# A change to a kernel

A Trainium2 kernel in Tile. Each change is traced through the code before it is run; then its result is given, and at the end why.

## The inputs

From the reference program:

~~~python
D_MODEL = 1024
BATCH = 1
SEQ = 512
DEPTH = 1
GRID_W = 64
CTX_LEN = 256
CONV_DIM = D_MODEL
CONV_WIDTH = 31
MLSTM_HEADS = 4
MLSTM_DIM = 2 * D_MODEL
MLSTM_HEAD_DIM = MLSTM_DIM // MLSTM_HEADS
QK_CONV_WIDTH = 5
CHUNK = 128
D_FF = 4 * D_MODEL
N_MOD = 6
EPS = 1e-6
M_INIT = -1e30
IN_SIZES = (CONV_DIM, CONV_DIM, MLSTM_DIM, MLSTM_DIM, MLSTM_DIM, MLSTM_DIM, 4 * MLSTM_HEADS, D_MODEL, D_MODEL)
IN_DIM = sum(IN_SIZES)
IN_SPLITS = tuple(sum(IN_SIZES[:i + 1]) for i in range(len(IN_SIZES) - 1))
kernel_name = 'hybrid_conformer_mlstm_prefix_dit'
_first_inputs = setup_inputs
_narrow_inputs = setup_inputs
~~~

The reference program's inputs, by name, type and shape:

~~~text
x: float32 [1, 512, 1024]
c: float32 [1, 1024]
ctx: float32 [1, 256, 1024]
c_ctx: float32 [1024]
w_mod: float32 [1, 1024, 6144]
b_mod: float32 [1, 6144]
norm1_g: float32 [1, 1024]
w_in: float32 [1, 1024, 12304]
mlstm_gate_b: float32 [1, 16]
qk_conv_w: float32 [1, 5, 4096]
conv_dw_w: float32 [1, 31, 1024]
conv_ln_g: float32 [1, 1024]
conv_ln_b: float32 [1, 1024]
w_conv_out: float32 [1, 1024, 1024]
mlstm_norm_g: float32 [1, 2048]
w_mlstm_out: float32 [1, 2048, 1024]
w_out: float32 [1, 1024, 1024]
norm2_g: float32 [1, 1024]
w_ff1: float32 [1, 1024, 4096]
w_ff2: float32 [1, 4096, 1024]
final_g: float32 [1024]
~~~

## The kernel

This version passes the check below. Parts that the changes do not touch are left out, as marked.

~~~python
from collections import deque
from contextlib import ExitStack
import concourse.bass as bass
from concourse import mybir
from concourse._compat import with_exitstack
from concourse.masks import make_identity
F32 = mybir.dt.float32
F32R = mybir.dt.float32r
AF = mybir.ActivationFunctionType
ALU = mybir.AluOpType
P = 128
D = 1024
KT = D // P
T = 512
C = 256
TOK = C + T
NT = T // P
H = 4
HD = 512
FF = 4096
NFF = FF // P
NS = 6
NX = 3
NE = 3
NWM = 4
LOWP = 800
EPS = 1e-6
NEG = -1e30
KS = HD ** -0.5
O_BM = 0
O_G1 = O_BM + 48
O_G2 = O_G1 + KT
O_LG = O_G2 + KT
O_LB = O_LG + KT
O_MG = O_LB + KT
O_GB = O_MG + 16
O_QK = O_GB + 1
O_DW = O_QK + 32 * 5
NCOL = O_DW + KT * 31
@with_exitstack
def block(ctx, tc, a, out):
    nc = tc.nc
    mm = nc.tensor.matmul
    cst = ctx.enter_context(tc.tile_pool(name="cst", bufs=1))
    wp = ctx.enter_context(tc.tile_pool(name="wp", bufs=4))
    hp = ctx.enter_context(tc.tile_pool(name="hp", bufs=8))
    dr = ctx.enter_context(tc.tile_pool(name="dr", bufs=1, space=bass.MemoryType.DRAM))
    col = cst.tile([P, NCOL], F32, name="col")
    ident = cst.tile([P, P], F32, name="ident")
    make_identity(nc, ident)
    ones = cst.tile([P, P], F32, name="ones")
    nc.gpsimd.memset(ones, 1.0)
    nhalf = cst.tile([P, 8], F32, name="nhalf")
    nc.gpsimd.memset(nhalf, -0.5)
    epsc = cst.tile([P, 1], F32, name="epsc")
    nc.gpsimd.memset(epsc, EPS)
    modc = cst.tile([P, 6, KT], F32, name="modc")
    affc = cst.tile([P, KT], F32, name="affc")
    zm = cst.tile([P, 8, 64], F32, name="zm")
    lns = [cst.tile([P, T], F32, name=f"lns{i}") for i in range(2)]
    def ccol(o, n=1):
        return col[:, o:o + n]
    def rstd_(dst, ms, n):
        nc.gpsimd.tensor_scalar(out=dst, in0=ms, scalar1=1.0, scalar2=EPS, op0=ALU.mult, op1=ALU.add)
        nc.gpsimd.tensor_tensor(out=dst, in0=dst, in1=nhalf[:, :n], op=ALU.pow)
    def rstd2(sq):
        nc.gpsimd.tensor_scalar(out=sq[:, 2:3], in0=sq[:, 0:1], scalar1=sq[:, 1:2], scalar2=EPS, op0=ALU.add, op1=ALU.add)
        nc.gpsimd.tensor_tensor(out=sq[:, 3:4], in0=sq[:, 2:3], in1=nhalf[:, :1], op=ALU.pow)
    def wraw(nm="wraw"):
        return wp.tile([P, D], F32, tag="wraw", name=nm, bufs=3)
    wlast = [None]
    mlast = [None]
    def wpiece(src, shape, scale=None, pin=lambda e, f: f()):
        k, n = shape
        raw = wraw()
        hi = wp.tile([P, D], F32R, tag="whi", name="whi")
        lo = wp.tile([P, D], F32R, tag="wlo", name="wlo")
        s = slice(0, k * n)
        nc.sync.dma_start(out=raw[:, s], in_=src)
        if scale is not None:
            nc.vector.tensor_tensor(out=raw, in0=raw, in1=scale, op=ALU.mult)
        pin("act", lambda: nc.scalar.copy(out=hi[:, s], in_=raw[:, s]))
        wlast[0] = pin("dve", lambda: nc.vector.tensor_tensor(out=lo[:, s], in0=raw[:, s], in1=hi[:, s].bitcast(F32),
                                                              op=ALU.subtract))
        return (hi[:, s].rearrange("p (k n) -> p k n", k=k), lo[:, s].rearrange("p (k n) -> p k n", k=k))
    def mm3(dst, l, r, start, stop):
        mm(dst, lhsT=l[0], rhs=r[0], start=start, stop=False)
        mm(dst, lhsT=l[0], rhs=r[1], start=False, stop=False)
        mlast[0] = mm(dst, lhsT=l[1], rhs=r[0], start=False, stop=stop)
    def split(hi, lo, src):
        nc.scalar.copy(out=hi, in_=src)
        return nc.vector.tensor_tensor(out=lo, in0=src, in1=hi.bitcast(F32), op=ALU.subtract)
    hT = [hp.tile([P, 2, TOK], F32R, tag="h", name=f"hT{k}") for k in range(KT)]
    def hsl(k, lo_, n):
        return hT[k][:, 0, lo_:lo_ + n], hT[k][:, 1, lo_:lo_ + n]
    def projT(dst, w, base, width):
        o = 0
        while o < width:
            n = min(512, width - o)
            for k in range(KT):
                mm3(dst[:, o:o + n], (w[0][:, k, :], w[1][:, k, :]), hsl(k, base + o, n), k == 0, k == KT - 1)
            o += n
    def projN(dsts, w, kp, base):
        for t, dst in enumerate(dsts):
            for kk in range(2):
                k = 2 * kp + kk
                mm3(dst, hsl(k, base + t * P, P), (w[0][:, kk, :], w[1][:, kk, :]), k == 0, k == KT - 1)
    cdr = dr.tile([KT, P, T], F32, name="cdr")
    hd = dr.tile([16, P, T], F32, name="hd")
    Hd = dr.tile([64, TOK], F32, name="Hd")
    sd = dr.tile([NS + NX + NE, P, T], F32, name="sd")
    queue = deque()
    def pump(n):
        while n > 0 and queue:
            queue.popleft()()
            n -= 1
    with ExitStack() as hs:
        hq2 = hs.enter_context(tc.tile_pool(name="hq2", bufs=2))
        hqa = hs.enter_context(tc.tile_pool(name="hqa", bufs=1))
        hq = hs.enter_context(tc.tile_pool(name="hq", bufs=1))
        p0s = ExitStack()
        p0 = p0s.enter_context(tc.tile_pool(name="p0", bufs=1))
        p0b = p0s.enter_context(tc.tile_pool(name="p0b", bufs=2))
        ps = ctx.enter_context(tc.tile_pool(name="ps", bufs=4, space=bass.MemoryType.PSUM))
        def bank(nm):
            return ps.tile([P, 512], F32, tag="b", name=nm, bufs=4)
        def bank_a(nm):
            return ps.tile([P, 512], F32, tag="a", name=nm, bufs=4)
        def crow(src, nm):
            r_ = p0.tile([P, D], F32, name=nm)
            nc.sync.dma_start(out=r_[0:1, :], in_=src)
            for n in range(2):
                nn = slice(n * 512, (n + 1) * 512)
                pc = bank("pcr")
                mm(pc, lhsT=ones[0:1, :], rhs=r_[0:1, nn], start=True, stop=True)
                slu = nc.scalar.activation(out=r_[:, nn], in_=pc, func=AF.Silu)
            return r_, slu
        pins = {}
        def pin(e, f):
            if e in pins:
                with tc.issue_after(pins[e].ins):
                    pins[e] = f()
            else:
                pins[e] = f()
            return pins[e]
        cL, pins["act"] = crow(a["c"][0:1, :], "cL")
        ssq = p0.tile([P, 6], F32, name="ssq")
        rs = p0.tile([P, 6], F32, name="rs")
        def xload(t):
            xt = p0.tile([P, D], F32, name=f"xt{t}")
            src = a["ctx"][t * P:(t + 1) * P, :] if t < 2 else a["x"][(t - 2) * P:(t - 1) * P, :]
            nc.sync.dma_start(out=xt, in_=src)
            return xt
        def xstat(t, xt, dve=False):
            junk = p0.tile([P, D], F32, tag=f"jnk{int(dve)}", name="junk")
            acc = ssq[:, t:t + 1]
            if dve:
                pin("dve", lambda: nc.vector.scalar_tensor_tensor(out=junk, in0=xt, scalar=1.0 / D, in1=xt, op0=ALU.mult,
                                                                  op1=ALU.mult, accum_out=acc))
            else:
                pin("act", lambda: nc.scalar.activation(out=junk, in_=xt, func=AF.Square, scale=1.0 / 32.0, accum_out=acc))
            rstd_(rs[:, t:t + 1], ssq[:, t:t + 1], 1)
        def xscale(t, xt, n):
            return nc.vector.tensor_scalar(out=xt[:, :n], in0=xt[:, :n], scalar1=rs[:, t:t + 1], scalar2=None,
                                           op0=ALU.mult)
        m1 = p0.tile([P, 2, KT, 2], F32, name="m1")
        def modload(j, parts=(1, 0)):
            r = {}
            for s in parts:
                raw = p0.tile([P, D], F32, tag="wm", name="wm", bufs=NWM)
                nc.sync.dma_start(out=raw, in_=a["wmt"][s, j])
                r[s] = raw
            return r
        def moddot1(j, c, cv, raw, s):
            return nc.vector.scalar_tensor_tensor(out=raw, in0=raw, scalar=1.0, in1=cv, op0=ALU.mult, op1=ALU.mult,
                                                  accum_out=m1[:, c, j, s:s + 1])
        def moddot(j, c, cv, raws=None):
            raws = raws or modload(j)
            for s in (1, 0):
                moddot1(j, c, cv, raws[s], s)
            modaff(j, c)
        def modaff(j, c):
            for s in (1, 0):
                nc.vector.tensor_scalar(out=m1[:, c, j, s:s + 1], in0=m1[:, c, j, s:s + 1],
                                        scalar1=ccol(O_BM + s * KT + j), scalar2=None, op0=ALU.add)
            return nc.vector.tensor_scalar(out=m1[:, c, j, 1:2], in0=m1[:, c, j, 1:2], scalar1=1.0,
                                           scalar2=ccol(O_G1 + j), op0=ALU.add, op1=ALU.mult)
        def hmake(j, c, pt, tl, o, p=lambda e, f: f()):
            n = len(tl) * P
            for i, xt in enumerate(tl):
                p("pe", lambda: nc.tensor.transpose(pt[:, i * P:(i + 1) * P], xt[:, j * P:(j + 1) * P], ident))
            hf = p0b.tile([P, T], F32, tag="hf", name="hf")
            hi, lo = hT[j][:, 0, o:o + n], hT[j][:, 1, o:o + n]
            p("act", lambda: nc.scalar.activation(out=hf[:, :n], in_=pt[:, :n], func=AF.Identity,
                                                  scale=m1[:, c, j, 1:2], bias=m1[:, c, j, 0:1]))
            p("act", lambda: nc.scalar.copy(out=hi, in_=hf[:, :n]))
            p("dve", lambda: nc.vector.tensor_tensor(out=lo, in0=hf[:, :n], in1=hi.bitcast(F32), op=ALU.subtract))
        xl = [xload(t + 2) for t in range(NT)]
        nc.sync.dma_start(out=col, in_=a["col"])
        raw0 = modload(0)
        for t in range(NT):
            xstat(t + 2, xl[t], t % 2 == 1)
        for t in range(NT - 1):
            pin("dve", lambda: xscale(t + 2, xl[t], 3 * P))
        pin("dve", lambda: moddot1(0, 0, cL, raw0[1], 1))
        pin("dve", lambda: xscale(NT + 1, xl[NT - 1], 3 * P))
        pin("dve", lambda: moddot1(0, 0, cL, raw0[0], 0))
        pin("dve", lambda: modaff(0, 0))
        sacc = [(bank_a if i < 4 else bank)("sacc") for i in range(NS)]
        off = lambda e, f: f()
        def products(j, w, rng):
            for i in rng:
                mm3(sacc[i], (w[0][:, i, :], w[1][:, i, :]), hsl(j, C, T), j == 0, j == KT - 1)
            pins["pe"] = mlast[0]
        def xrest(t):
            x_ = xl[t][:, 3 * P:]
            pin("act", lambda: nc.scalar.activation(out=x_, in_=x_, func=AF.Copy, scale=rs[:, t + 2:t + 3]))
        wn = wpiece(a["was"][0], (NS, P), pin=pin)
        hmake(0, 0, bank("pt"), xl, C, pin)
        for j in range(KT):
            w = wn
            if j < KT - 1:
                wn = wpiece(a["was"][j + 1], (NS, P), pin=off if j else pin)
                moddot(j + 1, 0, cL)
            if j == 0:
# ... lines 226 to 228 left out
            if j < KT - 1:
                hmake(j + 1, 0, bank("pt"), xl, C, (lambda e, f: pin(e, f) if e == "pe" else f()) if j else pin)
            if j == 0:
                xrest(2)
                xrest(3)
            products(j, w, range(NS // 2, NS))
        xc = [xload(t) for t in range(2)]
        for t in range(2):
            junk = p0.tile([P, D], F32, tag="jnk0", name="junk")
            nc.scalar.activation(out=junk, in_=xc[t], func=AF.Square, scale=1.0 / 32.0, accum_out=ssq[:, t:t + 1])
            rstd_(rs[:, t:t + 1], ssq[:, t:t + 1], 1)
            xscale(t, xc[t], D)
        cC, _ = crow(a["cc"][0:1, :], "cC")
        for i in range(NS):
            so = p0b.tile([P, T], F32, tag="hf", name="so")
            nc.scalar.activation(out=so, in_=sacc[i], func=AF.Sigmoid)
            nc.sync.dma_start(out=sd[i], in_=so)
        side = deque()
        def tick():
            if side:
                side.popleft()()
        def ctxpart(j):
            moddot(j, 1, cC)
            hmake(j, 1, bank("ptc"), xc, 0)
        for j in range(KT):
            side.append(lambda j=j: ctxpart(j))
        pools = {}
        def gates():
            with tc.tile_pool(name="p1", bufs=1) as p1:
                w = wpiece(a["wg"], (KT, P))
                Gc, Gl = bank_a("Gc"), bank_a("Gl")
                projT(Gc, w, 0, C)
                projT(Gl, w, C, T)
                msk = p1.tile([64, TOK], F32, name="msk")
                nc.sync.dma_start(out=msk, in_=a["msk"])
                one64 = p1.tile([64, TOK], F32, name="one64")
                nc.gpsimd.memset(one64, 1.0)
                Gs = p1.tile([P, TOK], F32, name="Gs")
                for r in range(4):
                    R = slice(32 * r, 32 * r + 32)
                    st = slice(None, None, -1) if r % 2 else slice(None)
                    gb = col[R, O_GB:O_GB + 1]
                    nc.scalar.activation(out=Gs[R, 0:C][:, st], in_=Gc[R, 0:C], func=AF.Identity, bias=gb)
                    nc.scalar.activation(out=Gs[R, C:TOK][:, st], in_=Gl[R, :], func=AF.Identity, bias=gb)
                zi = p1.tile([64, TOK], F32, name="zi")
                nc.scalar.copy(out=zi, in_=Gs[64:128, :])
                zf = Gs[0:64, :]
                L = p1.tile([64, TOK], F32, name="L")
                nc.vector.scalar_tensor_tensor(out=L, in0=zf, scalar=-1.0, in1=zf, op0=ALU.mult, op1=ALU.min)
                nc.scalar.activation(out=L, in_=L, func=AF.Exp)
                nc.scalar.activation(out=L, in_=L, func=AF.Ln, bias=ones[0:64, 0:1])
                nc.vector.scalar_tensor_tensor(out=L, in0=zf, scalar=0.0, in1=L, op0=ALU.min, op1=ALU.subtract)
                LM = p1.tile([64, TOK], F32, name="LM")
                nc.vector.tensor_tensor(out=LM, in0=L, in1=msk, op=ALU.mult)
                Fr = p1.tile([64, TOK], F32, name="Fr")
                Qp = p1.tile([64, TOK + 2], F32, name="Qp")
                Mx = p1.tile([64, TOK], F32, name="Mx")
                nc.gpsimd.memset(Qp, 0.0)
                nc.vector.tensor_tensor_scan(out=Mx, data0=L, data1=zi, initial=NEG, op0=ALU.add, op1=ALU.max)
                nc.vector.tensor_tensor_scan(out=Fr, data0=one64, data1=LM, initial=0.0, op0=ALU.mult, op1=ALU.add)
                nc.vector.tensor_tensor(out=LM, in0=L, in1=LM, op=ALU.subtract)
                nc.vector.tensor_tensor_scan(out=Qp[:, 1:TOK + 1][:, ::-1], data0=one64, data1=LM[:, ::-1],
                                             initial=0.0, op0=ALU.mult, op1=ALU.add)
                nc.vector.tensor_tensor(out=zi, in0=zi, in1=Fr, op=ALU.subtract)
                Hs = p1.tile([64, TOK], F32, name="Hs")
                Z = p1.tile([64, 2, T], F32, name="Z")
# ... lines 295 to 299 left out
                def finish():
                    pz = bank("pz")
                    for i in range(8):
                        nc.tensor.transpose(pz[:, i * 64:(i + 1) * 64], Z[:, i // 4, (i % 4) * P:(i % 4 + 1) * P],
                                            ident[0:64, 0:64])
                    nc.scalar.copy(out=zm.rearrange("p a b -> p (a b)"), in_=pz)
                return finish, p1
        def qk_tile(h, i, which, hi, lo):
            f = (16 if which == "k" else 0) + 4 * h + i
            w = wpiece(a["wqk"][f], (KT, P))
            raw = hq2.tile([P, 774], F32, tag="craw", name="craw")
            acc = hq2.tile([P, 770], F32, tag="cacc", name="cacc")
# ... lines 312 to 337 left out
        def glu_steps(j):
            up = hq2.tile([P, 8, 94], F32, tag="up", name="up")
            u = up[:, :, 15:79]
            def step(s):
                w = wpiece(a["wglu"][s, j], (KT, P))
                pg = bank("pg")
                projT(pg, w, C, T)
                pv = pg.rearrange("p (r c) -> p r c", r=8)
                if s:
                    nc.gpsimd.memset(up[:, :, 0:15], 0.0)
                    nc.gpsimd.memset(up[:, :, 79:94], 0.0)
                    nc.scalar.activation(out=u, in_=pv, func=AF.Sigmoid)
                else:
                    nc.vector.tensor_tensor(out=u, in0=pv, in1=u, op=ALU.mult)
                    conv31(j, up)
                tick()
            return [lambda: step(1), lambda: step(0)]
        def glu_tile(j):
            for st in glu_steps(j):
                st()
        def conv31(j, up):
            acc = hqa.tile([P, T], F32, tag="ca", name="ca", bufs=2)
            accv = acc.rearrange("p (r c) -> p r c", r=8)
            def tap(d):
                w_ = ccol(O_DW + 31 * j + d)
                if d == 0:
                    nc.scalar.activation(out=accv, in_=up[:, :, 0:64], func=AF.Copy, scale=w_)
                else:
                    nc.vector.scalar_tensor_tensor(out=accv, in0=up[:, :, d:d + 64], scalar=w_, in1=accv,
                                                   op0=ALU.mult, op1=ALU.add)
# ... lines 368 to 371 left out
        ln = {"m0": hqa.tile([P, T], F32, name="lnm0"), "s1": lns[0], "s2": lns[1]}
        def lnstat(j, acc, sq):
            if j == 0:
                pm0 = bank("pm0")
# ... lines 376 to 386 left out
        def lnfinish():
            mu, rv = ln["s1"], ln["s2"]
            p1_, p2_ = bank("ps1"), bank("ps2")
            mm(p1_, lhsT=ones, rhs=ln["s1"], start=True, stop=True)
            mm(p2_, lhsT=ones, rhs=ln["s2"], start=True, stop=True)
            nc.scalar.activation(out=mu, in_=p1_, func=AF.Copy, scale=1.0 / D)
            sq = hq2.tile([P, T], F32, tag="cacc", name="sq")
            nc.scalar.activation(out=sq, in_=mu, func=AF.Square)
            nc.vector.scalar_tensor_tensor(out=rv, in0=p2_, scalar=1.0 / D, in1=sq, op0=ALU.mult, op1=ALU.subtract)
            nc.vector.tensor_scalar(out=rv, in0=rv, scalar1=0.0, scalar2=None, op0=ALU.max)
            nc.scalar.activation(out=rv, in_=rv, func=AF.Sqrt, bias=epsc)
            nc.vector.reciprocal(out=rv, in_=rv)
        def ab_early(i):
            w = wpiece(a["wab"][i - NS], (KT, P))
            pg = bank("pab")
            projT(pg, w, C, T)
            so = hq2.tile([P, T], F32, tag="cacc", name="so")
            nc.scalar.activation(out=so, in_=pg, func=AF.Sigmoid)
            nc.sync.dma_start(out=sd[i], in_=so)
            tick()
        def k_proj(h):
            khi = pools["kv"].tile([P, 4, TOK], F32R, tag="kvh", name="khi")
            klo = pools["kv"].tile([P, 4, TOK], F32R, tag="kvl", name="klo")
            for i in range(4):
                qk_tile(h, i, "k", khi, klo)
            return khi, klo
        def q_proj(h):
            qhi = hq.tile([P, 4, T], F32R, tag="qh", name="qhi")
            qlo = hq.tile([P, 4, T], F32R, tag="ql", name="qlo")
            for i in range(4):
                qk_tile(h, i, "q", qhi, qlo)
            return qhi, qlo
        def p5_steps(h):
            sg = hq.tile([P, NT, HD], F32, tag="sg", name="sg")
            acc = []
            def step(kp):
                if kp == 0:
                    acc.extend(bank("p5") for _ in range(NT))
                projN(acc, wpiece(a["wp5"][h, kp], (2, HD)), kp, C)
                if kp == 3:
                    for t in range(NT):
                        nc.scalar.copy(out=sg[:, t, :], in_=acc[t])
            return sg, deque([lambda kp=kp: step(kp) for kp in range(4)])
        def attend(h, he, he2, khi, klo, qhi, qlo, more, mid):
            sg, p5 = p5_steps(h)
            def scores(t):
                sp = bank_a("spc"), bank_a("spl")
                tt = slice(t * P, (t + 1) * P)
                for x_, (o, n) in enumerate(((0, C), (C, T))):
                    for i in range(4):
                        mm3(sp[x_][:, :n], (qhi[:, i, tt], qlo[:, i, tt]),
                            (khi[:, i, o:o + n], klo[:, i, o:o + n]), i == 0, i == 3)
                return sp
# ... lines 440 to 443 left out
            for t in range(NT):
# ... lines 445 to 454 left out
                den = he2.tile([P, 4], F32, tag="den", name="den")
                E = []
                for d in range(2):
                    r = 32 * d + 4 * t + h
                    e = pools["E"].tile([P, TOK], F32, tag=f"E{d}", name=f"E{d}")
                    if d == 0:
                        nc.sync.dma_start(out=e[:, :dg + P], in_=Hd[r:r + 1, :dg + P].to_broadcast([P, dg + P]))
                    else:
                        nc.sync.dma_start(out=e[:, :C], in_=Hd[r:r + 1, T:TOK].to_broadcast([P, C]))
                        nc.sync.dma_start(out=e[:, dg:], in_=Hd[r:r + 1, t * P:T].to_broadcast([P, TOK - dg]))
                    sgn = 1 - 2 * d
                    nc.gpsimd.affine_select(out=e[:, dg:dg + P], in_=e[:, dg:dg + P], pattern=[[-sgn, P]],
                                            compare_op=ALU.is_ge, fill=NEG, base=0, channel_multiplier=sgn)
                    for o, n in ((0, dg + P),) if d == 0 else rng[1]:
                        nc.scalar.activation(out=e[:, o:o + n], in_=e[:, o:o + n], func=AF.Exp, bias=zm[:, t, r:r + 1])
                    for n_, (o, n) in enumerate(rng[d]):
                        nc.vector.scalar_tensor_tensor(out=e[:, o:o + n], in0=sp[n_][:, o - C * n_:o - C * n_ + n], scalar=KS,
                                                       in1=e[:, o:o + n], op0=ALU.mult, op1=ALU.mult,
                                                       accum_out=den[:, 2 * d + n_:2 * d + n_ + 1])
                    E.append(e)
                nc.vector.tensor_tensor(out=den[:, 0:3:2], in0=den[:, 0:3:2], in1=den[:, 1:4:2], op=ALU.add)
                dn = he2.tile([P, 2], F32, tag="dn", name="dn")
                nc.vector.scalar_tensor_tensor(out=dn, in0=den[:, 0:3:2], scalar=-1.0, in1=den[:, 0:3:2],
                                               op0=ALU.mult, op1=ALU.max)
                r = 4 * t + h
                nc.vector.tensor_tensor(out=dn, in0=dn, in1=zm[:, 4 + t, r:r + 33:32], op=ALU.max)
                nc.vector.reciprocal(out=dn, in_=dn)
                pm_ = he.tile([P, TOK], F32, tag="pm_", name="pm_")
                nc.vector.tensor_scalar(out=pm_[:, :dg + P], in0=E[0][:, :dg + P], scalar1=dn[:, 0:1],
                                        scalar2=None, op0=ALU.mult)
                for o, n in ((0, C), (dg, P)):
                    nc.vector.scalar_tensor_tensor(out=pm_[:, o:o + n], in0=E[1][:, o:o + n], scalar=dn[:, 1:2],
                                                   in1=pm_[:, o:o + n], op0=ALU.mult, op1=ALU.add)
                if t < NT - 1:
                    nc.vector.tensor_scalar(out=pm_[:, dg + P:], in0=E[1][:, dg + P:], scalar1=dn[:, 1:2],
                                            scalar2=None, op0=ALU.mult)
                if t < 2:
                    pth = he.tile([P, 6, P], F32R, tag=f"pth{t}", name="pth")
                    ptl = he.tile([P, 6, P], F32R, tag=f"ptl{t}", name="ptl")
                else:
                    if t == 2:
                        pth2 = hq.tile([P, 2, 6, P], F32R, tag="qh", name="pth2")
                        ptl2 = hq.tile([P, 2, 6, P], F32R, tag="ql", name="ptl2")
                    pth, ptl = pth2[:, t - 2], ptl2[:, t - 2]
                for hf in range(2):
                    tp = bank("tp")
                    for j in range(3):
                        jj = 3 * hf + j
                        nc.tensor.transpose(tp[:, j * P:(j + 1) * P], pm_[:, jj * P:(jj + 1) * P], ident)
                    js = slice(3 * hf, 3 * hf + 3)
                    split(pth[:, js, :], ptl[:, js, :], tp[:, :384].rearrange("p (j t) -> p j t", j=3))
                Ps.append((pth, ptl))
            pump(9)
            nc.scalar.activation(out=sg, in_=sg, func=AF.Sigmoid)
            vhi = pools["kv"].tile([P, 6, HD], F32R, tag="kvh", name="vhi")
            vlo = pools["kv"].tile([P, 6, HD], F32R, tag="kvl", name="vlo")
            pv = [(bank_a if j < 2 else bank)("pv") for j in range(6)]
            for kp in range(4):
                projN(pv, wpiece(a["wv"][h, kp], (2, HD)), kp, 0)
            for j in range(6):
                split(vhi[:, j, :], vlo[:, j, :], pv[j])
            def store(t, hm):
                st = he.tile([P, HD], F32, tag="st", name="st")
                nc.vector.transpose(out=st, in_=hm)
                for i in range(4):
                    nc.sync.dma_start(
                        out=hd[4 * h:4 * h + 4, :, t * P + 32 * i:t * P + 32 * i + 32].rearrange(
                            "k (b r) c -> r (k b) c", r=32),
                        in_=st[32 * i:32 * i + 32, :].rearrange("r (b c) -> r b c", c=32))
            for t in range(NT):
                po = bank("po")
                for j in range(6):
                    mm3(po, (Ps[t][0][:, j, :], Ps[t][1][:, j, :]), (vhi[:, j, :], vlo[:, j, :]), j == 0, j == 5)
                hm = he2.tile([P, HD], F32, tag="hm", name="hm")
                sq = he2.tile([P, 2], F32, tag="sq", name="sq")
                nc.scalar.activation(out=hm, in_=po, func=AF.Square, scale=HD ** -0.5, accum_out=sq[:, 0:1])
                rstd_(sq[:, 1:2], sq[:, 0:1], 1)
                nc.vector.scalar_tensor_tensor(out=hm, in0=po, scalar=sq[:, 1:2], in1=sg[:, t, :],
                                               op0=ALU.mult, op1=ALU.mult)
                store(t, hm)
                if mid and t == 1:
                    mid()
            pump(9)
        glu_tile(0)
        for i in range(NS, NS + NX):
            ab_early(i)
        qh = q_proj(0)
        while side:
            tick()
        p0s.close()
        pools["kv"] = hs.enter_context(tc.tile_pool(name="kvp", bufs=1))
        fin, _ = gates()
        kh = k_proj(0)
        fin()
        he = hs.enter_context(tc.tile_pool(name="he", bufs=1))
        he2 = hs.enter_context(tc.tile_pool(name="he2", bufs=2))
        pools["E"] = hs.enter_context(tc.tile_pool(name="heE", bufs=2))
        def lnend():
            pump(9)
            lnfinish()
        for h in range(H):
            if h:
                kh = k_proj(h)
                if h == H - 1:
                    glu_tile(7)
                qh = q_proj(h)
            if h < H - 1:
                attend(h, he, he2, *kh, *qh, lambda: glu_steps(2 * h + 1), None)
            else:
                attend(h, he, he2, *kh, *qh,
                              lambda: [lambda i=i: ab_early(i) for i in range(NS + NX, NS + NX + NE)], lnend)
            if h < H - 1:
                glu_tile(2 * h + 2)
    with ExitStack() as fs:
        ma = fs.enter_context(tc.tile_pool(name="ma", bufs=1))
        mp = fs.enter_context(tc.tile_pool(name="mp", bufs=16))
        m1p = fs.enter_context(tc.tile_pool(name="m1p", bufs=1))
        m2p = fs.enter_context(tc.tile_pool(name="m2p", bufs=3))
        m3p = fs.enter_context(tc.tile_pool(name="m3p", bufs=1))
        def big(shape, dt, nm):
            return ma.tile(shape, dt, tag="big", name=nm)
        def m4(shape, dt, nm):
            return mp.tile(shape, dt, tag="m", name=nm, bufs=8)
        def s2(nm, dt=F32):
            return mp.tile([P, T], dt, tag="s", name=nm, bufs=16)
        def h6(shape, dt, nm):
            return hp.tile(shape, dt, tag="h", name=nm)
        def t2(nm, n=T):
            return m2p.tile([P, n], F32, tag="t2", name=nm)
        cvb = big([P, KT, T], F32, "cv")
        cv = [cvb[:, j, :] for j in range(KT)]
        for j in range(KT):
            nc.sync.dma_start(out=cv[j], in_=cdr[j])
        cB = m3p.tile([P, D], F32, tag="r1", name="cB")
        nc.sync.dma_start(out=cB, in_=a["c"][0:1, :].to_broadcast([P, D]))
        nc.scalar.activation(out=cB, in_=cB, func=AF.Silu)
        mods = deque((ch, j) for ch in (2, 3, 4, 5) for j in range(KT))
        mraw = deque()
        def modfetch():
            if mods:
                ch, j = mods.popleft()
                raw = wp.tile([P, D], F32, tag="wm", name="wmt", bufs=2)
                nc.gpsimd.dma_start(out=raw, in_=a["wmt"][ch, j])
                mraw.append((ch, j, raw))
        def mod(after=None):
            if not mraw:
                return
            ch, j, raw = mraw.popleft()
            with tc.issue_after((after or wlast[0]).ins):
                nc.vector.scalar_tensor_tensor(out=raw, in0=raw, scalar=1.0, in1=cB, op0=ALU.mult, op1=ALU.mult,
                                               accum_out=modc[:, ch, j:j + 1])
            if j == KT - 1:
                nc.vector.tensor_tensor(out=modc[:, ch, :], in0=modc[:, ch, :], in1=ccol(O_BM + ch * KT, KT),
                                        op=ALU.add)
            modfetch()
        modfetch()
        modfetch()
        for j in range(KT):
            nc.vector.tensor_tensor(out=cv[j], in0=cv[j], in1=lns[0], op=ALU.subtract)
            nc.vector.tensor_tensor(out=cv[j], in0=cv[j], in1=lns[1], op=ALU.mult)
            lsilu = nc.scalar.activation(out=cv[j], in_=cv[j], func=AF.Silu, scale=ccol(O_LG + j), bias=ccol(O_LB + j))
        sig = [s2(f"sig{i}") for i in range(16)]
        for i in range(NS + NX + NE):
            nc.sync.dma_start(out=sig[i], in_=sd[i])
        def ab_tile(i):
            w = wpiece(a["wab"][i - NS], (KT, P))
            pg = bank("pab")
            projT(pg, w, C, T)
            with tc.issue_after(lsilu.ins):
                nc.scalar.activation(out=sig[i], in_=pg, func=AF.Sigmoid)
        for i in range(NS + NX + NE, 16):
            ab_tile(i)
            mod()
        act = []
        for j in range(KT):
            aj = m4([P, 2, T], F32R, "act")
            split(aj[:, 0, :], aj[:, 1, :], cv[j])
            act.append(aj)
        hm_ = []
        def hmload(k):
            if k == 0:
                hb = big([P, KT, 2, T], F32R, "hmT")
                hm_.extend(hb[:, i, :, :] for i in range(KT))
            if k >= KT:
                hm_.append(h6([P, 2, T], F32R, "hmT"))
            raw = t2("hraw")
            nc.sync.dma_start(out=raw, in_=hd[k])
            nc.scalar.activation(out=hm_[k][:, 0, :], in_=raw, func=AF.Copy, scale=ccol(O_MG + k))
            nc.vector.scalar_tensor_tensor(out=hm_[k][:, 1, :], in0=raw, scalar=ccol(O_MG + k),
                                           in1=hm_[k][:, 0, :].bitcast(F32), op0=ALU.mult, op1=ALU.subtract)
        for k in range(16):
            queue.append(lambda k=k: hmload(k))
        def row(src, r_, after=None):
            pr = bank("pr")
            with tc.issue_after((after or mlast[0]).ins):
                nc.tensor.transpose(pr[0:KT, 0:P], src, ident)
            t_ = t2("rowt", P)
            nc.scalar.copy(out=t_[0:KT, :], in_=pr[0:KT, 0:P])
            rd = dr.tile([KT, P], F32, name="rowd")
            nc.sync.dma_start(out=rd, in_=t_[0:KT, :])
            nc.sync.dma_start(out=r_, in_=rd.rearrange("j p -> (j p)")[None, :].to_broadcast([P, D]))
            return r_
        for j in range(KT):
# ... lines 658 to 662 left out
            pump(2)
            mod()
        ga1 = row(modc[:, 2, :], m1p.tile([P, D], F32, tag="r2", name="ga1"))
        yT = []
        ws = []
        for j in range(KT):
            pc = bank("pym")
            for s in range(2):
# ... lines 671 to 674 left out
                if s == 0:
                    mod()
            if j == KT - 1:
                ws = [wpiece(a["wo"][k], (1, D), ga1) for k in range(2)]
            y_ = sig[KT + j]
            nc.vector.tensor_tensor(out=y_, in0=pc, in1=y_, op=ALU.mult)
            nc.vector.tensor_tensor(out=y_, in0=y_, in1=sig[j], op=ALU.add)
            yt = m4([P, 2, T], F32R, "yT")
            split(yt[:, 0, :], yt[:, 1, :], y_)
            yT.append(yt)
            mod()
            if j == 6:
                nc.vector.tensor_scalar(out=affc, in0=modc[:, 4, :], scalar1=1.0, scalar2=None, op0=ALU.add)
                nc.vector.tensor_tensor(out=affc, in0=affc, in1=ccol(O_G2, KT), op=ALU.mult)
        x1 = []
        for t in range(NT):
            x_ = h6([P, D], F32, "x1")
            nc.sync.dma_start(out=x_, in_=a["x"][t * P:(t + 1) * P, :])
            x1.append(x_)
        aff2 = row(affc, h6([P, D], F32, "aff2"))
        sh2 = row(modc[:, 3, :], h6([P, D], F32, "sh2"))
        po = [(bank_a if i < 4 else bank)("pwo") for i in range(8)]
        NP1 = 5
        for k in range(KT):
            if k >= 2:
                ws.append(wpiece(a["wo"][k], (1, D), ga1))
            w = ws[k]
            if k < NP1:
                for t in range(NT):
                    tt = slice(t * P, (t + 1) * P)
                    for n in range(2):
                        nn = slice(n * 512, (n + 1) * 512)
                        mm3(po[2 * t + n], (yT[k][:, 0, tt], yT[k][:, 1, tt]), (w[0][:, 0, nn], w[1][:, 0, nn]),
                            k == 0, False)
        def w1first(i):
            raw = wraw()
            nc.sync.dma_start(out=raw, in_=a["w1"][i])
            hl = [[], []]
            for n in range(2):
                nn = slice(n * 512, (n + 1) * 512)
                hi, lo = s2("w1h", F32R), s2("w1l", F32R)
                split(hi, lo, raw[:, nn])
                for p_, x_ in ((0, hi), (1, lo)):
                    hl[p_] += [x_[:, k * P:(k + 1) * P] for k in range(4)]
            return hl
        w1 = [w1first(i) for i in range(4)]
        h2T = big([P, 2, KT, T], F32R, "h2T")
        sqs = [m2p.tile([P, 4], F32, name=f"ss{t}", bufs=1) for t in range(NT)]
        xhs = {}
        tlast = [None]
        def last_part(t):
            tt = slice(t * P, (t + 1) * P)
            for n in range(2):
                nn = slice(n * 512, (n + 1) * 512)
                for k in range(NP1, KT):
                    w = ws[k]
                    mm3(po[2 * t + n], (yT[k][:, 0, tt], yT[k][:, 1, tt]), (w[0][:, 0, nn], w[1][:, 0, nn]),
                        False, k == KT - 1)
                nc.vector.tensor_tensor(out=x1[t][:, nn], in0=po[2 * t + n], in1=x1[t][:, nn], op=ALU.add)
                nc.scalar.activation(out=po[2 * t + n], in_=x1[t][:, nn], func=AF.Square, scale=1.0 / 32.0,
                                     accum_out=sqs[t][:, n:n + 1])
            rstd2(sqs[t])
            return mlast[0]
        def scaled(t, hf):
            hh = slice(hf * 512, (hf + 1) * 512)
            xh = xhs[t, hf] = t2("xh")
            nc.vector.scalar_tensor_tensor(out=xh, in0=x1[t][:, hh], scalar=sqs[t][:, 3:4], in1=aff2[:, hh],
                                           op0=ALU.mult, op1=ALU.mult)
            nc.vector.tensor_tensor(out=xh, in0=xh, in1=sh2[:, hh], op=ALU.add)
        def turned(t, after):
            tt = slice(t * P, (t + 1) * P)
            for hf in range(2):
                pt = bank_a("pt2")
                with tc.issue_after(after.ins):
                    for k in range(4):
                        nc.tensor.transpose(pt[:, k * P:(k + 1) * P], xhs[t, hf][:, k * P:(k + 1) * P], ident)
                ptv = pt.rearrange("p (k t) -> p k t", k=4)
                kk = slice(4 * hf, 4 * hf + 4)
                tlast[0] = split(h2T[:, 0, kk, tt], h2T[:, 1, kk, tt], ptv)
        last_part(0)
        scaled(0, 0)
        scaled(0, 1)
        last_part(1)
        scaled(1, 0)
        turned(0, last_part(2))
        scaled(1, 1)
        l3 = last_part(3)
        scaled(2, 0)
        turned(1, l3)
        def rest(after):
            scaled(2, 1)
            scaled(3, 0)
            turned(2, after)
            scaled(3, 1)
            turned(3, after)
        NG = 8
        fg = m3p.tile([P, D], F32, tag="r1", name="fg")
        nc.sync.dma_start(out=fg, in_=a["fg"][0:1, :].to_broadcast([P, D]))
        def w1load(g):
            r = []
            for i in range(4):
                w = wpiece(a["w1"][4 * g + i], (KT, P))
                r.append([[w[p_][:, k, :] for k in range(KT)] for p_ in range(2)])
                mod(tlast[0])
            return r
        def ff1(g, ws):
            r = []
            pfs = []
            if g == 0:
                pfs = [bank("pf") for _ in range(4)]
            for o, n in ((0, 256), (256, 256)) if g == 0 else ():
                if o:
                    rest(mlast[0])
                for i in range(4):
                    for k in range(KT):
                        mm3(pfs[i][:, o:o + n], (ws[i][0][k], ws[i][1][k]),
                            (h2T[:, 0, k, o:o + n], h2T[:, 1, k, o:o + n]), k == 0, k == KT - 1)
            for i in range(4):
                w = ws[i]
                if g == 0:
                    pf = pfs[i]
                else:
                    pf = bank("pf")
                    for k in range(KT):
                        mm3(pf, (w[0][k], w[1][k]), (h2T[:, 0, k, :], h2T[:, 1, k, :]), k == 0, k == KT - 1)
                rl = t2("rl")
                nc.scalar.activation(out=rl, in_=pf, func=AF.Relu)
                nc.scalar.activation(out=rl, in_=rl, func=AF.Square)
                ft = h6([P, 2, T], F32R, "fT") if g % 2 == 0 else m4([P, 2, T], F32R, "fT")
                split(ft[:, 0, :], ft[:, 1, :], rl)
                r.append(ft)
            return r
        def w2load(g):
            r = []
            for i in range(4):
                raw = wraw("w2raw")
                nc.sync.dma_start(out=raw, in_=a["w2"][4 * g + i])
                nc.vector.tensor_tensor(out=raw, in0=raw, in1=ga2, op=ALU.mult)
                hi = m4([P, D], F32R, "w2h")
                nc.scalar.copy(out=hi, in_=raw)
                lo = []
                for n in range(2):
                    nn = slice(n * 512, (n + 1) * 512)
                    l_ = s2("w2l", F32R)
                    nc.vector.tensor_tensor(out=l_, in0=raw[:, nn], in1=hi[:, nn].bitcast(F32), op=ALU.subtract)
                    lo.append(l_)
                r.append((hi, lo))
            return r
        def ff2(g, ft, w2):
            for t in range(NT):
                tt = slice(t * P, (t + 1) * P)
                if g == NG - 1:
                    sq = m2p.tile([P, 4], F32, tag="ss", name="ss")
                for n in range(2):
                    nn = slice(n * 512, (n + 1) * 512)
                    pf = bank("pf2")
                    for i in range(4):
                        mm3(pf, (ft[i][:, 0, tt], ft[i][:, 1, tt]), (w2[i][0][:, nn], w2[i][1][n]), i == 0, i == 3)
                    nc.vector.tensor_tensor(out=x1[t][:, nn], in0=pf, in1=x1[t][:, nn], op=ALU.add)
                    if g == NG - 1:
                        xh = t2("xh")
                        nc.scalar.activation(out=xh, in_=x1[t][:, nn], func=AF.Square, scale=1.0 / 32.0,
                                             accum_out=sq[:, n:n + 1])
                        nc.vector.tensor_tensor(out=x1[t][:, nn], in0=x1[t][:, nn], in1=fg[:, nn], op=ALU.mult)
                if g == NG - 1:
                    rstd2(sq)
                    for n in range(2):
                        nn = slice(n * 512, (n + 1) * 512)
                        if n:
                            nc.vector.tensor_scalar(out=x1[t][:, nn], in0=x1[t][:, nn], scalar1=sq[:, 3:4],
                                                    scalar2=None, op0=ALU.mult)
                        else:
                            nc.scalar.activation(out=x1[t][:, nn], in_=x1[t][:, nn], func=AF.Copy, scale=sq[:, 3:4])
                        nc.sync.dma_start(out=out[t * P:(t + 1) * P, nn], in_=x1[t][:, nn])
        prev = None
        for g in range(NG):
            ft = ff1(g, w1)
            m_ = mlast[0]
            if g + 1 < NG:
                w1 = w1load(g + 1)
            if g == 0:
                ga2 = row(modc[:, 5, :], m1p.tile([P, D], F32, tag="r2", name="ga2"), m_)
            if prev is not None:
                ff2(*prev)
            w2 = w2load(g)
            prev = (g, ft, w2)
        ff2(*prev)
def _layout(np, i):
    x = np.ascontiguousarray
    f = {k: np.asarray(v) for k, v in i.items()}
    w_in = f["w_in"][0]
    d = {"x": x(f["x"][0]), "ctx": x(f["ctx"][0]), "c": x(f["c"]), "fg": x(f["final_g"][None, :])}
    def cols(v, n=P):
        return v.reshape(-1, n).T
    def tiles(w, n):
        k, m = w.shape
        return x(w.reshape(k // P, P, m // n, n).transpose(2, 1, 0, 3))
    gcol = np.zeros(P, np.int64)
    for r in range(P):
        kind = 1 if r < 64 else 0
        dirn = (r // 32) % 2
        gcol[r] = dirn * 8 + kind * 4 + r % 4
# ... lines 877 to 879 left out
    d["col"] = x(np.concatenate([
        cols(f["b_mod"][0]), cols(f["norm1_g"][0]), cols(f["norm2_g"][0]), cols(f["conv_ln_g"][0]),
        cols(f["conv_ln_b"][0]), cols(f["mlstm_norm_g"][0]), gb[gcol][:, None], qw, dw], axis=1))
    wm = f["w_mod"][0]
    d["wmt"] = x(wm.T.reshape(6, KT, P, D))
    d["cc"] = x(f["c_ctx"][None, :])
    d["wg"] = x(tiles(w_in[:, 10240:10256][:, gcol], P)[0].reshape(P, -1))
    d["wglu"] = tiles(w_in[:, 0:2048], P).reshape(2, KT, P, -1)
    d["wqk"] = tiles(w_in[:, 2048:6144], P).reshape(32, P, -1)
    def nat(w):
        return x(w.reshape(4, 2, P, H, HD).transpose(3, 0, 2, 1, 4).reshape(H, 4, P, -1))
    d["wv"] = nat(w_in[:, 6144:8192])
    d["wp5"] = nat(w_in[:, 8192:10240])
# ... lines 893 to 910 left out
def build(shapes):
    import concourse.bacc as bacc
    import concourse.tile as tile
    nc = bacc.Bacc("TRN2", target_bir_lowering=False, num_devices=1, dynamic_dma_scratch_size=4096)
    aps = {k: nc.dram_tensor(f"in_{k}", s, F32, kind="ExternalInput").ap() for k, s in shapes.items()}
    out = nc.dram_tensor("out_0_dram", (T, D), F32, kind="ExternalOutput").ap()
    with tile.TileContext(nc) as tc:
        block(tc, aps, out)
    return nc
def kernel(**inputs):
    import numpy as np
    from concourse.bass_utils import run_bass_kernel_spmd
    d = _layout(np, inputs)
    nc = build({k: v.shape for k, v in d.items()})
    r = run_bass_kernel_spmd(nc, [{f"in_{k}": v for k, v in d.items()}], core_ids=[0])
    return np.asarray(r.results[0]["out_0_dram"]).reshape(1, T, D)
~~~

## The check

Each version is built for the chip and then run in the instruction-level simulator with its race detector on. The run must end, and the outputs must be finite and agree with the reference within bounds. A version can fail by a data race, a semaphore race, a deadlock, NaN or inf, wrong values, a read of memory that it has not written, or a refusal by the build. The simulator fills memory that was never written with NaN and refuses most reads of bytes that still belong to an earlier tile. Tile gives a tile its slot at its first write; tiles of one tag take their slots in the order in which the code first writes them, while other ready work may be reordered; a deadlock over slots is found when the kernel is built.

## Change 1, to the kernel above

~~~diff
--- before.py
+++ after.py
@@ -20,8 +20,8 @@
 FF = 4096
 NFF = FF // P
 NS = 6
-NX = 3
-NE = 3
+NX = 5
+NE = 2
 NWM = 4
 LOWP = 800
 EPS = 1e-6
@@ -238,7 +238,9 @@
             nc.scalar.activation(out=junk, in_=xc[t], func=AF.Square, scale=1.0 / 32.0, accum_out=ssq[:, t:t + 1])
             rstd_(rs[:, t:t + 1], ssq[:, t:t + 1], 1)
             xscale(t, xc[t], D)
-        cC, _ = crow(a["cc"][0:1, :], "cC")
+        cC = p0.tile([P, D], F32, name="cC")
+        nc.sync.dma_start(out=cC, in_=a["cc"][0:1, :].to_broadcast([P, D]))
+        nc.scalar.activation(out=cC, in_=cC, func=AF.Silu)
         for i in range(NS):
             so = p0b.tile([P, T], F32, tag="hf", name="so")
             nc.scalar.activation(out=so, in_=sacc[i], func=AF.Sigmoid)
@@ -514,13 +516,22 @@
             for j in range(6):
                 split(vhi[:, j, :], vlo[:, j, :], pv[j])
             def store(t, hm):
-                st = he.tile([P, HD], F32, tag="st", name="st")
+                st = he2.tile([P, HD], F32, tag="st", name="st")
+                if h == H - 1:
+                    th = bank_a("th")
+                    for i in range(4):
+                        nc.tensor.transpose(th[:, i * P:(i + 1) * P], hm[:, i * P:(i + 1) * P], ident)
+                    nc.scalar.copy(out=st, in_=th)
+                    nc.sync.dma_start(out=hd[4 * h:4 * h + 4, :, t * P:(t + 1) * P].rearrange("i p t -> p i t"),
+                                      in_=st.rearrange("p (i t) -> p i t", i=4))
+                    return
                 nc.vector.transpose(out=st, in_=hm)
                 for i in range(4):
                     nc.sync.dma_start(
                         out=hd[4 * h:4 * h + 4, :, t * P + 32 * i:t * P + 32 * i + 32].rearrange(
                             "k (b r) c -> r (k b) c", r=32),
                         in_=st[32 * i:32 * i + 32, :].rearrange("r (b c) -> r b c", c=32))
+            pend = None
             for t in range(NT):
                 po = bank("po")
                 for j in range(6):
@@ -531,11 +542,16 @@
                 rstd_(sq[:, 1:2], sq[:, 0:1], 1)
                 nc.vector.scalar_tensor_tensor(out=hm, in0=po, scalar=sq[:, 1:2], in1=sg[:, t, :],
                                                op0=ALU.mult, op1=ALU.mult)
-                store(t, hm)
+                if h < H - 1:
+                    store(t, hm)
+                elif pend:
+                    store(*pend)
+                pend = (t, hm)
                 if mid and t == 1:
                     mid()
             pump(9)
-        glu_tile(0)
+            if h == H - 1:
+                store(*pend)
         for i in range(NS, NS + NX):
             ab_early(i)
         qh = q_proj(0)
@@ -552,19 +568,20 @@
         def lnend():
             pump(9)
             lnfinish()
+        glus = iter(range(KT))
         for h in range(H):
             if h:
                 kh = k_proj(h)
-                if h == H - 1:
-                    glu_tile(7)
+                if h == 1 or h == H - 1:
+                    glu_tile(next(glus))
                 qh = q_proj(h)
             if h < H - 1:
-                attend(h, he, he2, *kh, *qh, lambda: glu_steps(2 * h + 1), None)
+                attend(h, he, he2, *kh, *qh, lambda: glu_steps(next(glus)), None)
             else:
                 attend(h, he, he2, *kh, *qh,
                               lambda: [lambda i=i: ab_early(i) for i in range(NS + NX, NS + NX + NE)], lnend)
             if h < H - 1:
-                glu_tile(2 * h + 2)
+                glu_tile(next(glus))
     with ExitStack() as fs:
         ma = fs.enter_context(tc.tile_pool(name="ma", bufs=1))
         mp = fs.enter_context(tc.tile_pool(name="mp", bufs=16))
@@ -625,6 +642,7 @@
         for i in range(NS + NX + NE, 16):
             ab_tile(i)
             mod()
+        mod()
         act = []
         for j in range(KT):
             aj = m4([P, 2, T], F32R, "act")
@@ -694,7 +712,7 @@
         aff2 = row(affc, h6([P, D], F32, "aff2"))
         sh2 = row(modc[:, 3, :], h6([P, D], F32, "sh2"))
         po = [(bank_a if i < 4 else bank)("pwo") for i in range(8)]
-        NP1 = 5
+        NP1 = 4
         for k in range(KT):
             if k >= 2:
                 ws.append(wpiece(a["wo"][k], (1, D), ga1))
@@ -722,7 +740,7 @@
         sqs = [m2p.tile([P, 4], F32, name=f"ss{t}", bufs=1) for t in range(NT)]
         xhs = {}
         tlast = [None]
-        def last_part(t):
+        def last_part(t, between=None):
             tt = slice(t * P, (t + 1) * P)
             for n in range(2):
                 nn = slice(n * 512, (n + 1) * 512)
@@ -733,6 +751,8 @@
                 nc.vector.tensor_tensor(out=x1[t][:, nn], in0=po[2 * t + n], in1=x1[t][:, nn], op=ALU.add)
                 nc.scalar.activation(out=po[2 * t + n], in_=x1[t][:, nn], func=AF.Square, scale=1.0 / 32.0,
                                      accum_out=sqs[t][:, n:n + 1])
+                if n == 0 and between:
+                    between()
             rstd2(sqs[t])
             return mlast[0]
         def scaled(t, hf):
@@ -758,15 +778,16 @@
         scaled(1, 0)
         turned(0, last_part(2))
         scaled(1, 1)
-        l3 = last_part(3)
+        last_part(3, lambda: turned(1, mlast[0]))
         scaled(2, 0)
-        turned(1, l3)
-        def rest(after):
-            scaled(2, 1)
-            scaled(3, 0)
-            turned(2, after)
-            scaled(3, 1)
-            turned(3, after)
+        scaled(2, 1)
+        def rest(i):
+            if i == 1:
+                scaled(3, 0)
+                turned(2, mlast[0])
+            elif i == 2:
+                scaled(3, 1)
+                turned(3, mlast[0])
         NG = 8
         fg = m3p.tile([P, D], F32, tag="r1", name="fg")
         nc.sync.dma_start(out=fg, in_=a["fg"][0:1, :].to_broadcast([P, D]))
@@ -783,12 +804,12 @@
             if g == 0:
                 pfs = [bank("pf") for _ in range(4)]
             for o, n in ((0, 256), (256, 256)) if g == 0 else ():
-                if o:
-                    rest(mlast[0])
                 for i in range(4):
                     for k in range(KT):
                         mm3(pfs[i][:, o:o + n], (ws[i][0][k], ws[i][1][k]),
                             (h2T[:, 0, k, o:o + n], h2T[:, 1, k, o:o + n]), k == 0, k == KT - 1)
+                    if not o:
+                        rest(i)
             for i in range(4):
                 w = ws[i]
                 if g == 0:
@@ -832,20 +853,25 @@
                         mm3(pf, (ft[i][:, 0, tt], ft[i][:, 1, tt]), (w2[i][0][:, nn], w2[i][1][n]), i == 0, i == 3)
                     nc.vector.tensor_tensor(out=x1[t][:, nn], in0=pf, in1=x1[t][:, nn], op=ALU.add)
                     if g == NG - 1:
-                        xh = t2("xh")
-                        nc.scalar.activation(out=xh, in_=x1[t][:, nn], func=AF.Square, scale=1.0 / 32.0,
+                        if n == 0:
+                            xo = h6([P, D], F32, "xo")
+                        nc.vector.tensor_tensor(out=xo[:, nn], in0=x1[t][:, nn], in1=fg[:, nn], op=ALU.mult)
+                        nc.scalar.activation(out=pf, in_=x1[t][:, nn], func=AF.Square, scale=1.0 / 32.0,
                                              accum_out=sq[:, n:n + 1])
-                        nc.vector.tensor_tensor(out=x1[t][:, nn], in0=x1[t][:, nn], in1=fg[:, nn], op=ALU.mult)
+                        if n == 0:
+                            nc.vector.tensor_scalar(out=sq[:, 2:3], in0=sq[:, 0:1], scalar1=EPS, scalar2=None,
+                                                    op0=ALU.add)
                 if g == NG - 1:
-                    rstd2(sq)
+                    nc.scalar.activation(out=sq[:, 3:4], in_=sq[:, 1:2], func=AF.Sqrt, bias=sq[:, 2:3])
+                    nc.vector.reciprocal(out=sq[:, 3:4], in_=sq[:, 3:4])
                     for n in range(2):
                         nn = slice(n * 512, (n + 1) * 512)
                         if n:
-                            nc.vector.tensor_scalar(out=x1[t][:, nn], in0=x1[t][:, nn], scalar1=sq[:, 3:4],
+                            nc.scalar.activation(out=xo[:, nn], in_=xo[:, nn], func=AF.Copy, scale=sq[:, 3:4])
+                        else:
+                            nc.vector.tensor_scalar(out=xo[:, nn], in0=xo[:, nn], scalar1=sq[:, 3:4],
                                                     scalar2=None, op0=ALU.mult)
-                        else:
-                            nc.scalar.activation(out=x1[t][:, nn], in_=x1[t][:, nn], func=AF.Copy, scale=sq[:, 3:4])
-                        nc.sync.dma_start(out=out[t * P:(t + 1) * P, nn], in_=x1[t][:, nn])
+                        (nc.scalar if n else nc.sync).dma_start(out=out[t * P:(t + 1) * P, nn], in_=xo[:, nn])
         prev = None
         for g in range(NG):
             ft = ff1(g, w1)
~~~

### Trace

1. Hunks in order.
 - NX 3→5, NE 3→2: row count of `sd`, the ranges of `ab_early`, `sig` loads and `ab_tile`.
 - `cC`: broadcast DMA plus Silu in p0; no `crow`, so no "b" bank.
 - `store`: `st` moves from he (bufs 1) to he2 (bufs 2); the last head transposes on TensorE through `bank_a("th")`.
 - `pend`: the last head stores one trip late.
 - `glu_tile(0)` removed; a `glus` iterator numbers the GLU tiles.
 - One extra `mod()` after the `ab_tile` loop.
 - NP1 5→4: four `wo` pieces held.
 - `last_part` gains `between`; `turned(1)`, `scaled(2,1)` and `rest(i)` move.
 - `ff2` tail: `xo` in tag "h", squares written into `pf`, Sqrt and reciprocal, ACT-issued store.

2. Are all 16 gates still produced? The sigmoids of `sacc` write sd[0..5]; early calls write 6..10; the last attend gets 11 and 12. `sd` has 13 rows, the loads take sig[0..12], and `ab_tile` does 13, 14, 15. First-write order in tag "s" stays 0..15. The trips give three `mod()` calls and the added line a fourth, where trips 12..15 gave four before. Later consumers of `modc` see the same count.

3. Does `cC` hold the row on every partition? The DMA uses `to_broadcast([P, D])`, filling 128 partitions with 1024 values, and Silu runs in place over all of it. `moddot(j, 1, cC)` reads it afterwards under the same name. Both instructions touch one tile, so Tile orders them.

4. GLU numbering. h=0: attend takes 0, then `glu_tile` 1. h=1: 2 before `q_proj`, 3 in attend, 4 after. h=2: 5 in attend, 6 after. h=3: 7 before `q_proj`. That is eight `next` calls for KT=8, ascending, if `more` is called once per attend; that call is in a left-out line. A second call in the old code would have repeated a tile, and `lnstat` would have counted it twice, so one call is the consistent reading. Tile 0 still comes first, so the `j == 0` branch of `lnstat` precedes the others. The removed call also took ticks, but `while side: tick()` drains `side` before `p0s.close()`.

5. Could GLU 0 inside attend jam the "b" banks? `p5_steps` holds four. `pg` from GLU 1 was drawn in the same attend before, and `pm0` is a further short-lived tile of that tag. The p5 matmuls write banks already owned and need nothing from GLU, so their copies can release the banks. The exact interleaving is left out; the printed lines show no cycle.

6. Does the new transpose give the same layout? Old: st[32i+r, 32(4k+b)+c] = hm[32i+c, 128k+32b+r], sent to hd[4h+k, 32b+r, 128t+32i+c]. New: th[p, 128i+tok] = hm[tok, 128i+p], sent to hd[4h+i, p, 128t+tok]. These agree for every element. `th` is 512 fp32, exactly one bank; ScalarE evacuates it to SBUF, which the PSUM page of the Trainium skill permits, and the DMA reads SBUF.

7. `hm` has two slots; does the delay lock it? t=0: hm0 is kept. t=1: hm1 is written, then store(0). t=2: hm2 needs hm0's slot, whose last reader is already in the program; then store(1). t=3: hm3 takes hm1's slot, then store(2). After `pump(9)` comes store(3). `pend` is a non-empty tuple, so `elif pend` holds from t=1. All four stores occur, before `hmload` reads `hd`. The "a" banks are free of `scores`, and the two `pv` there end with their splits.

8. Space at attend, per partition: cst 9448, wp 53248, hp 49152, hq2 18368, hqa 6144, hq 24576, kvp 24576: 185512. Then he 17408, he2 about 4192, heE 12288 gave 219400; with st at 4096 in he2 and gone from he, about 221448. 224 KiB less the 4096 scratch is 225280, leaving about 3832 before left-out tags. The gates phase of the passing version already holds 185512 plus p1 (nine tiles of 3072, Qp 3080, Z 4096 = 34824): 220336. The new total at attend is 1112 above that. A small risk remains, because left-out lines may add tags in he.

9. NP1=4 keeps ws[4..7] live in four "whi" and four "wlo" slots. Piece 4 takes the slot of piece 0, whose matmuls are in trip k=0; piece 7 takes that of piece 3, read at k=3. `w1first` draws only `wraw` and "s" tiles. The next `wpiece` is in `w1load(1)`, after `last_part`. Accumulation covers k=0..3 then 4..7 with one start and one stop.

10. "t2" has three slots. Writes: (0,0), (0,1), (1,0); `turned(0)` frees two; (1,1) then takes (0,0)'s. `turned(1)` runs between the halves of `last_part(3)`, after (1,1) exists, with `mlast[0]` read at call time as the n=0 matmul. Then (2,0) takes (0,1)'s slot, (2,1) takes (1,0)'s, (3,0) takes (1,1)'s, and (3,1) takes (2,0)'s after `turned(2)`. Every releasing transpose is emitted before the writer. The `pt2` banks reuse po[0..3], finished in `last_part(0)` and `last_part(1)`.

11. Is h2T complete when read? The o=0 pass reads columns 0..255, filled by `turned(0)` and `turned(1)`. `rest(1)` and `rest(2)` write 256..511 after i=1 and i=2, before the o=256 pass. The second start=True in each pf bank clears bits, not data, and the first half has finished; nothing adds to it later. `tlast` is set before `w1load(1)`.

12. Tail. `xo` is drawn four times from tag "h": x1 holds four of eight slots and the fT tiles of g=6 hold the others, released by ff2(6), emitted before ff2(7). `xo` is written from x1·fg before scaling, both halves. The square goes to `pf` after VectorE has read it: fp32 ScalarE output in PSUM, one tile, ordered. sq0+EPS is the bias and sq1 the input of Sqrt, so the reciprocal gives 1/sqrt(mean+EPS). All columns used are written first. A DMA from ACT is an HWDGE issuer per the DMA page.

13. Weighing: no fault follows from a printed line. The riskiest new access is hm2 over hm0 with the delayed store, closed by `store(*pend)` at t=1. Left-out lines touch the space margin, the bank interleaving in step 5 and the single `more` call. The forecast is a version that runs to the end with matching values.

Verdict before the run: it passes the check (chance of passing: 86 in 100).

### Result

The version passed the check. It also gave the right result on a Trainium2 chip.

## Why change 1 passed

A near version produced NaN or inf:

~~~text
NonfiniteError: pr_8458 has 128 nan elements, 12.5%
~~~

From that version to this one:

~~~diff
--- before.py
+++ after.py
@@ -643,4 +643,5 @@
             ab_tile(i)
             mod()
+        mod()
         act = []
         for j in range(KT):
~~~

The tight place is the supply of `mod()` calls. `mods` holds 32 entries, and each call fills one column of `modc` for the next of them. `ga2 = row(modc[:, 5, :], ...)` at g=0 needs all 32, because chapter 5 comes last.

The change shortens `for i in range(NS + NX + NE, 16)` to trips 13, 14 and 15, so it gives three calls where 12..15 gave four. The added `mod()` restores the fourth. The printed calls then number 4, 8 in the `pump(2)` loop, 16 in the `pym` loop and 4 in `w1load(1)`, which is 32.

The near version differs only by that line and reaches 31. Column 7 of chapter 5 is then unwritten when `row` transposes it, and its bias addition at `j == KT - 1` has not run either. The transpose makes that column one row of 128 of the 8 × 128 values in `pr`: 128 NaN, 12.5%, as in `pr_8458 has 128 nan elements, 12.5%`.

The rule comes from the check: memory never written holds NaN. Tile orders the accesses that exist and cannot supply a missing write. Left-out lines stand in two of the loops, but the message fits a shortage of exactly one call. Of the rows, `ga2` is the likely one, as the others have spare calls by this count.

The trace in hindsight. Step 2 decided it: three trips plus the added line equal the old four. It did not count to the deadline, where 32 calls are needed and 32 are made, and step 13 ranked the `hm` slot above this place.

Step 8 has a wrong figure: "he2 about 4192". Before padding, 2 × (16 + 8 + 2048 + 8) is 4160, so the new total at attend is 221416 and the excess over the gates phase 1080.

The single call of `more` in step 4, the bank interleaving in step 5 and the space margin in step 8 rested on left-out lines. The result settles that the build fits, does not lock and gives right values, in the simulator and on the chip.

To carry over. When a change shortens a loop that also drives a side queue, as `ab_tile` with `mod()`, count the queue's calls up to the first read that needs its last entry; here 32 are needed and 32 are made.
